# A change to a kernel

A Trainium2 kernel in raw Bass. Each change is traced through the code before it is run; then its result is given, and at the end why.

## The inputs

From the reference program:

~~~python
D_MODEL = 1024
BATCH = 1
SEQ = 1024
DEPTH = 2
N_META = 16
N_A_LAYERS = DEPTH // 2
N_B_LAYERS = DEPTH - N_A_LAYERS
POOL_WINDOWS = (2, 4, 8, 16)
N_POOL_GROUPS = len(POOL_WINDOWS)
POOL_GROUP_DIM = D_MODEL // N_POOL_GROUPS
HEAD_DIM = 64
N_Q_HEADS = D_MODEL // HEAD_DIM
N_KV_HEADS = max(1, N_Q_HEADS // 8)
GROUP = N_Q_HEADS // N_KV_HEADS
ATTN_DIM = N_Q_HEADS * HEAD_DIM
KV_DIM = N_KV_HEADS * HEAD_DIM
WINDOW = 128
BLOCK = 128
N_BUCKETS = 32
MAX_DISTANCE = 128
D_FF = (((8 * D_MODEL + 2) // 3 + 255) // 256) * 256
EPS = 1e-6
PAD_FRONT = (-N_META) % BLOCK
DEPTH_2 = 1
D_MIX = D_MODEL
D_A = D_MIX // 2
D_B = D_MIX - D_A
HEAD_A = 64
G_A = D_A // HEAD_A
HEAD_B = 64
H_B = D_B // HEAD_B
CHUNK = 128
DECAY_RANK = 64
ICLR_RANK = 64
LN_EPS = 1e-5
GN_EPS = 64e-5
ALPHA = (2 * DEPTH_2) ** 0.25
BETA = (8 * DEPTH_2) ** -0.25
N_COLS_A = 3 * D_A
N_COLS_B = 4 * D_B + DECAY_RANK + ICLR_RANK
N_COLS = N_COLS_A + N_COLS_B
_drawn_inputs = setup_inputs
def setup_inputs(seed=0):
    out = dict(first_inputs(seed))
    for name, value in second_inputs(seed + 1).items():
        if name != "x":
            out[name + "_2"] = value
    return out
def setup_inputs(seed=0):
    import zlib
    import numpy as np
    out = dict(_drawn_inputs(seed))
    spreads = {}
    factors = {'b_k': 24.984,
     'b_q': 3.522,
     'sinks': 8.0,
     'ln_v_g_2': 6.254,
     'ln_v_b_2': 28.554,
     'w_up_2': 4.854,
     'k_k_2': 25.876,
     'gn_g_2': 8.0,
     'gn_b_2': 42.921,
     'ln_b_2': 2.858,
     'b_spatial_2': 3.606}
    for name, (base, spread) in spreads.items():
        noise = np.random.default_rng([zlib.crc32(name.encode()), seed]).standard_normal(out[name].shape)
        drawn = base * np.exp(spread * noise) if base else spread * noise
        out[name] = __import__('jax').numpy.asarray(drawn.astype(out[name].dtype))
    for name, factor in factors.items():
        out[name] = (out[name] * factor).astype(out[name].dtype)
    return out
~~~

## The kernel

This version passes the check below. Parts that the changes do not touch are left out, as marked.

~~~python
import concourse.bass as bass
from concourse import mybir
from contextlib import ExitStack, contextmanager
from itertools import count, groupby
f32 = mybir.dt.float32
f32r = mybir.dt.float32r
ALU = mybir.AluOpType
ACT = mybir.ActivationFunctionType
P = 128
D = 1024
KC = D // P
SEQ = 1024
META = 16
NT = SEQ // P
TOK = META + SEQ
# ... lines 16 to 22 left out
PAD = P - META
NEG = -1e30
TILES_META = [(0, META)] + [(META + P * i, P) for i in range(NT)]
TILES_SEQ = [(P * i, P) for i in range(NT)]
SLICES_META = [(0, 348), (348, 346), (694, 346)]
# ... lines 28 to 79 left out
    same = (s // CHUNK) == (t // CHUNK)
# ... lines 81 to 123 left out
class Builder:
    def __init__(self, nc, ctx, ins, out):
        self.nc, self.ctx, self.ins, self.out = nc, ctx, ins, out
        self.eps = self.sb(ctx, "eps", [P, 1])
        self.ident = self.sb(ctx, "identity", [P, P])
        self.scopes = []
        self.first = self.sb(ctx, "first_weights", [P, 512])
# ... lines 131 to 134 left out
        self.Y = self.sb(ctx, "Y", [P, NT + 1, D])
# ... lines 136 to 141 left out
        first = self.first[:, :].rearrange("p (k f) -> p k f", f=P)
        return [first[:, 2 * i:2 * i + 2] for i in range(2)]
    def sb(self, ctx, name, shape, dt=f32, side="left"):
        return ctx.enter_context(self.nc.sbuf_tensor(name, shape, dt, side=side))
    def ps(self, ctx, name, shape, dt=f32):
# ... lines 147 to 167 left out
    def alloc_x(self, ctx, name, tokens, side="left"):
# ... lines 169 to 180 left out
def pool_stage(b, fetch, residual, store, post_gain, pre_gain, bias):
# ... lines 182 to 186 left out
    with b.stage() as ctx:
# ... lines 188 to 204 left out
        tp = b.ps(ctx, "pool_tp", [P, KC, P])
# ... lines 206 to 212 left out
        def cols(t):
# ... lines 214 to 220 left out
        with nc.Block() as block:
            @block.sync
            def _(sp):
# ... lines 224 to 228 left out
                def keep(t):
                    sp.wait_ge(s["x"], t + 1)
                    sp.dma_start(store[cols(t), :], b.Y[0:rows(t), t]).then_inc(s["stored"], 16)
# ... lines 232 to 241 left out
                sp.dma_start(b.ident[:, :], ins["cst"][:, C_ID:C_ID + P]).then_inc(s["gains"], 16)
# ... lines 243 to 266 left out
            def _(act):
                act.wait_ge(s["eps"], 1)
                def square(t, src, row, total, root):
# ... lines 270 to 272 left out
                    act.activation(st[0:r, row + 1, t:t + 1], st[0:r, row, t:t + 1], ACT.Sqrt, bias=b.eps[0:r], scale=1.0 / D).then_inc(s[root], 1)
# ... lines 274 to 278 left out
                for k in range(N + 5):
# ... lines 280 to 297 left out
                    if 0 <= t < N:
                        act.wait_ge(s["tp"], t + 1)
                        act.activation(b.XH[:, :, cols(t)], turned(t)[:, :, 0:rows(t)], ACT.Copy).then_inc(s["xh"], 1)
# ... lines 301 to 303 left out
            def _(dve):
# ... lines 305 to 307 left out
                def low(t):
                    if 0 <= t < N:
                        dve.wait_ge(s["xh"], t + 1)
                        dve.tensor_tensor(b.XL[:, :, cols(t)], turned(t)[:, :, 0:rows(t)], b.XH[:, :, cols(t)].bitcast(f32), ALU.subtract).then_inc(s["xl"], 1)
                inverted(0)
                inverted(1)
                for k in range(N + 5):
# ... lines 315 to 328 left out
                    if 0 <= t < N:
# ... lines 330 to 333 left out
                        if t >= 2:
                            dve.wait_ge(s["tp"], t - 1)
# ... lines 336 to 353 left out
            def _(pe):
# ... lines 355 to 360 left out
                for k in range(N + 4):
# ... lines 362 to 382 left out
                    if 0 <= t < N:
# ... lines 384 to 396 left out
                        last.then_inc(s["tp"], 1)
# ... lines 398 to 413 left out
class Tail:
    STEPS = 5
    def __init__(self, b, ctx, name, tiles, residual, store, post_gain, pre_gain=None, modulate=None, cols=None,
                 ready=None, junk=None, tp=None, sole=False, loads=2, slots=2, lag_2=2, lag_h=3, lag_l=None):
        self.b, self.tiles, self.residual, self.store = b, tiles, residual, store
# ... lines 419 to 421 left out
        self.cols = cols or (lambda t: slice(tiles[t][0], tiles[t][0] + tiles[t][1]))
        self.ready = ready or (lambda eng, t: None)
# ... lines 424 to 432 left out
        self.tp = tp if tp is not None else b.ps(ctx, name + "tp", [P, slots, KC, P])
# ... lines 434 to 465 left out
        s, Y, xn = self.s, self.b.Y, self.xn
# ... lines 467 to 477 left out
    def _square(self, act, t, row, total, root):
# ... lines 479 to 481 left out
        act.activation(st[0:r, row + 1, t:t + 1], st[0:r, row, t:t + 1], ACT.Sqrt, bias=self.b.eps[0:r], scale=1.0 / D).then_inc(self.s[root], 1)
    def scalar(self, act, k):
# ... lines 484 to 487 left out
        if 0 <= k - lag < self.N and not self.modulate:
# ... lines 489 to 491 left out
            if self.gpre is None:
                r = self.tiles[t][1]
                act.wait_ge(s["r2"], t + 1)
                if t >= 2:
                    act.wait_ge(s["tp"], t - 1)
                act.activation(self.xn[0:r, t % 2], self.b.Y[0:r, t], ACT.Copy, scale=self.st[0:r, 5, t:t + 1]).then_inc(s["xn"], 1)
        if 0 <= k - self.lag_h < self.N:
            t = k - self.lag_h
            for i, f in enumerate(self._halves(t)):
                act.wait_ge(s["tp"], t + i + 1)
                act.activation(self.b.XH[:, f, self.cols(t)], self.tp[:, t % self.slots, f, 0:self.tiles[t][1]], ACT.Copy).then_inc(s["xh"], 1)
    def vector(self, dve, k):
        s, st, Y, xn = self.s, self.st, self.b.Y, self.xn
# ... lines 505 to 527 left out
    def _low(self, dve, t):
        if 0 <= t < self.N:
            r, o = self.tiles[t][1], self.cols(t)
            for i, f in enumerate(self._halves(t)):
                dve.wait_ge(self.s["xh"], t + i + 1)
                dve.tensor_tensor(self.b.XL[:, f, o], self.tp[:, t % self.slots, f, 0:r], self.b.XH[:, f, o].bitcast(f32), ALU.subtract).then_inc(self.s["xl"], 1)
    def _second(self, dve, t):
        s, st, Y, xn = self.s, self.st, self.b.Y, self.xn
# ... lines 536 to 538 left out
        if self.modulate:
            dve.wait_ge(s["x"], t + 1)
            if t >= 2:
                dve.wait_ge(s["tp"], t - 1)
            dve.tensor_tensor(xn[0:r, t % 2], Y[0:r, t], self.scale[0:r], ALU.mult).then_inc(s["r2"], 1)
        else:
            dve.wait_ge(s["sd2"], t + 1)
            dve.reciprocal(st[0:r, 5, t:t + 1], st[0:r, 4, t:t + 1]).then_inc(s["r2"], 1)
            if self.gpre is not None:
                dve.wait_ge(s["r2"], t + 1)
                if t >= 2:
                    dve.wait_ge(s["tp"], t - 1)
# ... lines 551 to 553 left out
    def tensor(self, pe, t):
# ... lines 555 to 558 left out
        for half in self._halves(t):
            for f in range(half.start, half.stop):
                last = pe.transpose(self.tp[:, t % self.slots, f, 0:r], self.xn[0:r, t % 2, f * P:(f + 1) * P], self.b.ident[0:r, 0:r])
            last.then_inc(self.s["tp"], 1)
def ffn_stage(b, fetch, name, layer, tiles, slices, tail_lag, make_tail):
    nc, ins = b.nc, b.ins
    NS, NTL = len(slices), len(tiles)
# ... lines 566 to 570 left out
    wdn = ins["w_down"][layer]
    with b.stage() as ctx:
        rawd = b.sb(ctx, name + "rawd", [P, D])
        dH = b.sb(ctx, name + "dH", [P, 2, D], f32r)
        dL = b.sb(ctx, name + "dL", [P, 2, D], f32r)
        hH = b.sb(ctx, name + "hH", [P, 2, 2, TOK], f32r)
        hL = b.sb(ctx, name + "hL", [P, 2, 2, TOK], f32r)
        dn = b.ps(ctx, name + "dn", [P, 4, 512])
        w0H = b.sb(ctx, name + "w0H", [P, 2, KC, P], f32r)
        w0L = b.sb(ctx, name + "w0L", [P, 2, KC, P], f32r)
        with ExitStack() as early:
            w1H = b.sb(early, name + "w1H", [P, 2, KC, P], f32r)
            w1L = b.sb(early, name + "w1L", [P, 2, KC, P], f32r)
            raw = b.sb(early, name + "raw", [P, 2, KC, P])
            sg = b.sb(early, name + "sg", [P, 2, WMAX])
            hf = b.sb(early, name + "hf", [P, 2, WMAX])
            gu = b.ps(early, name + "gu", [P, 2, 2, 512])
# ... lines 588 to 594 left out
        def gate_src(q):
            return wgu[:, bass.ds(q, 1)].rearrange("p c k f -> p (c k) f")
        def up_src(q):
            return wgu[:, bass.ds(NQ + q, 1)].rearrange("p c k f -> p (c k) f")
        def down_src(q):
            return wdn[bass.ds(q * P, P), :]
        with nc.Block() as block:
# ... lines 602 to 688 left out
            def _(dve):
                def split_gate_up(q, slot, first=False):
                    if first:
                        for i in range(PIECES):
                            k = slice(2 * i, 2 * i + 2)
# ... lines 694 to 817 left out
QUARTER = 4 * P
def strassen_ffn(b, fetch, name, layer, off, NS, make_tail):
    nc, ins = b.nc, b.ins
    half = 512 + off // 2
# ... lines 822 to 826 left out
    wdn = ins["w_down"][layer]
    h_out = nc.dram_tensor(name + "hidden", [P, NQ, 2 * half], f32, kind="Internal").ap()
    fetched = 16 * b.fetched
    FIRST_TILE = 1 if off else 0
    with b.stage() as ctx:
        ps = b.ps(ctx, name + "ps", [P, 8, 512])
        with ExitStack() as early:
            with ExitStack() as plain:
                rawE_plain = b.sb(plain, name + "rawE_plain", [P, 8, QUARTER])
            lowE = b.sb(early, name + "lowE", [P, 8, QUARTER], f32r)
# ... lines 837 to 843 stand in the diff
        with ExitStack() as plain:
            ring_plain = b.sb(plain, name + "ring_plain", [P, R, 4, 512])
        ring = b.sb(ctx, name + "ring", [P, R, 4, 512], f32r)
        KB = b.sb(ctx, name + "kb", [P, HQ, 512])
        strips = b.sb(ctx, name + "strips", [P, 512]) if off else None
        Y = b.Y[:, :, :].rearrange("p t d -> p (t d)")
        rawO = Y[:, 0:8 * QUARTER].rearrange("p (s f) -> p s f", f=QUARTER)
        lowO = b.Y_rounded[:, 0:8 * QUARTER].rearrange("p (s f) -> p s f", f=QUARTER)
        highO = b.Y_rounded[:, 8 * QUARTER:15 * QUARTER].rearrange("p (s f) -> p s f", f=QUARTER)
# ... lines 853 to 858 stand in the diff
        s = {n: b.sem(ctx, name + n) for n in ("r0", "chi", "clo", "cls", "sv", "sh", "sl", "t", "hi", "lo", "prod", "cp", "c", "g1", "g2", "h", "chain",
                                               "ad", "h2", "l2", "pd", "ev", "acc", "last", "meta", "strips", "msum", "mout")}
        s_md = [b.sem(ctx, f"{name}md{p}") for p in range(2)]
        s_w = [[b.sem(ctx, f"{name}w{n}{p}") for n in "abc"] for p in range(2)]
        s_st = [[b.sem(ctx, f"{name}st{h}{p}") for h in range(2)] for p in range(2)]
        s_ld = [b.sem(ctx, f"{name}ld{r}") for r in range(R)]
        bank_a, bank_b = ((0, 1, 7, 2), (3, 4, 5, 6)) if off else ((4, 5, 6, 7), (0, 1, 2, 3))
        META_BANK = 6
        tp = ps[:, bank_b[0]:bank_b[0] + 4].rearrange("p (s c) (f t) -> p s (c f) t", s=2, t=P)
# ... lines 868 to 875 left out
        tail = make_tail(ctx, out_ready, tp)
        def group(g):
            return ps[:, NS * g:NS * (g + 1), 0:W]
# ... lines 879 to 892 left out
        PIECES_LO = (slice(0, 2), slice(2, 5, 2), slice(5, 7), slice(7, 8))
        PIECES_HI = (slice(0, 2), slice(2, 4), slice(4, 6), slice(6, 7))
        def src(q, upper, k):
            return wgu[:, bass.ds((NQ if upper else 0) + q, 1), QUARTER * k:QUARTER * (k + 1)].rearrange("p c f -> p (c f)")
        def src_both(q):
            return wgu[:, bass.ds(NQ + q, 1)].rearrange("p c (k f) -> p (c k) f", f=QUARTER)
        def hidden(q, i):
            return h_out[:, bass.ds(q, 1), half * i:half * (i + 1)].rearrange("p c t -> p (c t)")
        def hidden_tiles(q, i):
            return h_out[:, q, off + 512 * i:off + 512 * (i + 1)]
        def down(q, f):
            return wdn[P * q:P * (q + 1), 512 * f:512 * (f + 1)]
# ... lines 905 to 940 left out
        def sources(n):
            p, j = steps[n]
            both = [(slice(0, 2), ring_plain[:, n % R, 0:2])]
            if p in ("P5", "P6"):
                return [(slice(0, 1), KS[:, j:j + 1]), (slice(1, 2), KB[:, j:j + 1])]
            if p == "P1" and j >= R:
                return [(slice(0, 1), ring_plain[:, n % R, 0:1]), (slice(1, 2), KB[:, j:j + 1])]
# ... lines 948 to 961 left out
        with nc.Block() as block:
            @block.sync
            def _(sp):
                def fetch_a(q, par):
                    sp.dma_start(raw[par][:, 0], src(q, False, 0)).then_inc(s_w[par][0], 16)
                def fetch_b(q, par):
                    sp.dma_start(raw[par][:, 3:5], src_both(q)).then_inc(s_w[par][1], 16)
# ... lines 969 to 975 stand in the diff
                def body(i, par, m, first=False, more=True):
                    if more:
                        sp.wait_ge(s["prod"], 7 * i + 1)
                        fetch_a(i + 4, par)
                    if off and par == 0:
                        sp.wait_ge(s["meta"], m + 2)
# ... lines 982 to 991 left out
                for k in range(2):
                    sp.dma_start(raw[0][:, 6, 2 * P * k:2 * P * (k + 1)], wgu[:, 0, QUARTER + 2 * P * k:QUARTER + 2 * P * (k + 1)]).then_inc(s_w[0][2] if k else s["r0"], 16)
# ... lines 994 to 997 left out
                if off:
# ... lines 999 to 1035 left out
                if off:
# ... lines 1037 to 1060 left out
            def _(act):
# ... lines 1062 to 1081 left out
                def classical_silu(q):
                    for i in range(2):
# ... lines 1084 to 1086 left out
                        act.activation(tm[:, 0, 3 * i], group(CLASSICAL[q][i]), ACT.Silu).then_inc(s["g1"], 1)
                def sum_high(n, at):
                    act.wait_ge(s["sv"], at)
                    act.activation(sx[:, n, 0], sx_plain[:, n, 1], ACT.Copy).then_inc(s["sh"], 1)
                def body(i, par, first=0, more=True):
# ... lines 1092 to 1096 left out
                    act.activation(tm[:, par, 0], group(a_group(par)), ACT.Copy).then_inc(s["cp"], 1)
# ... lines 1098 to 1101 left out
                    act.activation(tm[:, par, 2], group(C_GROUP), ACT.Copy).then_inc(s["cp"], 1)
# ... lines 1103 to 1106 left out
                    if off:
                        act.wait_ge(s["meta"], half_of(i, par) + 2)
                    act.activation(tm[:, par, 1], group(a_group(par)), ACT.Copy).then_inc(s["cp"], 1)
# ... lines 1110 to 1113 left out
                    act.activation(tm[:, par, 0], tm[:, par, 0], ACT.Silu).then_inc(s["g1"], 1)
                    act.wait_ge(s["prod"], 7 * i + 7)
                    act.activation(tm[:, par, 3], group(a_group(par)), ACT.Silu).then_inc(s["g2"], 1)
# ... lines 1117 to 1135 left out
                act.activation(quarter(b.XH, 0, 1), tm[:, 1].rearrange("p a n w -> p a (n w)"), ACT.Copy).then_inc(s["sh"], 1)
# ... lines 1137 to 1151 left out
                def copies(first, banks, half_rows, feature, wait_tail=False):
                    for t in range(4):
                        act.wait_ge(s["pd"], 4 * first + t + 1)
                        act.activation(b.Y[:, FIRST_TILE + 4 * half_rows + t, 512 * feature:512 * (feature + 1)], ps[:, banks[t]], ACT.Copy).then_inc(s["ev"], 1)
# ... lines 1156 to 1158 left out
                done = {HQ + AHEAD: (HQ - 1, bank_a, 0, 0), 2 * HQ + AHEAD: (2 * HQ - 1, bank_b, 1, 1), 3 * HQ + AHEAD: (3 * HQ - 1, bank_a, 0, 1)}
                tails = 0
                for n in range(R - 1, len(steps)):
                    if n in done:
                        copies(*done[n])
                    if off and n == 2 * R:
                        act.wait_ge(s["meta"], N // 2 + 2)
# ... lines 1166 to 1172 stand in the diff
                        tails += 1
                    step_high(n)
                for t in range(4):
                    act.wait_ge(s["pd"], 4 * OUTER + t + 1)
                    act.activation(b.Y[:, FIRST_TILE + 4 + t, 0:512], ps[:, bank_a[t]], ACT.Copy).then_inc(s["last"], 1)
                    tail.scalar(act, tails + t)
                for k in range(tails + 4, tail.N + tail.STEPS):
                    tail.scalar(act, k)
            @block.vector
            def _(dve):
                def classical_low():
                    for k in range(2):
                        f = slice(2 * P * k, 2 * P * (k + 1))
                        dve.wait_ge(s["chi"], k + 1)
                        dve.tensor_tensor(low[0][:, 0, f], b.first[:, f], high[0][:, 0, f].bitcast(f32), ALU.subtract).then_inc(s["clo"], 1)
                    for k in range(2):
                        f = slice(2 * P * k, 2 * P * (k + 1))
# ... lines 1190 to 1198 left out
                def classical_hidden(q):
                    for i in range(2):
                        dve.wait_ge(s["g1"], 2 * q + i + 1)
                        dve.wait_ge(s["cls"], 4 * q + 3 + i)
                        if q:
                            dve.wait_ge(s_st[0][i], 16 * q)
                            if off:
                                dve.wait_ge(s["meta"], 1)
                        dve.tensor_tensor(tm[:, 0, 1 + i], tm[:, 0, 3 * i], group(CLASSICAL[q][2 + i]), ALU.mult).then_inc(s["h"], 1)
                s2 = tm[:, 1].rearrange("p a n w -> p a (n w)")
# ... lines 1209 to 1211 left out
                def combine(out, x, y, op, at):
                    dve.wait_ge(s["sv"], at)
# ... lines 1214 to 1236 left out
                def at(m, par):
                    return (16 * (m + 1) if par == 0 else 16 * (m + 2), 16 * (m + 2), 16 * (m + 2))
                def body(i, par, m, wait=True, more=True):
                    o = 1 - par
                    if more:
                        made_sums(o, i + 1, wait, *at(m + par, o))
# ... lines 1243 to 1246 left out
                    dve.tensor_tensor(tm[:, par, 1], tm[:, par, 1], group(C_GROUP), ALU.add).then_inc(s["c"], 1)
# ... lines 1248 to 1250 left out
                    dve.tensor_tensor(tm[:, par, 2], tm[:, par, 2], group(a_group(par)), ALU.add).then_inc(s["c"], 1)
# ... lines 1252 to 1254 left out
                    dve.tensor_tensor(tm[:, par, 0], tm[:, par, 0], group(C_GROUP), ALU.add).then_inc(s["c"], 1)
                    dve.wait_ge(s["g1"], 4 + i + 1)
                    dve.tensor_tensor(tm[:, par, 1], tm[:, par, 1], tm[:, par, 0], ALU.mult).then_inc(s["h"], 1)
                    dve.wait_ge(s["g2"], i + 1)
                    dve.tensor_tensor(tm[:, par, 2], tm[:, par, 2], tm[:, par, 3], ALU.mult).then_inc(s["h"], 1)
# ... lines 1260 to 1272 left out
                made_sums(0, 0, False, *at(0, 0))
# ... lines 1274 to 1297 left out
                def add_out(first, banks, half_rows, feature, ev):
                    for t in range(4):
# ... lines 1300 to 1302 left out
                        dve.tensor_tensor(y, y, ps[:, banks[t]], ALU.add).then_inc(s["acc"], 1)
                done = {4 * HQ + AHEAD: (4 * HQ - 1, bank_b, 0, 1, 8), 5 * HQ + AHEAD: (5 * HQ - 1, bank_a, 1, 1, 4), 6 * HQ + AHEAD: (6 * HQ - 1, bank_b, 0, 0, 0)}
# ... lines 1305 to 1315 left out
            def _(pe):
                def matmul3(o, wh, wl, xh, xl, first, last):
                    pe.matmul(o, wh, xh, start=first, stop=False, skip_group_check=True)
                    pe.matmul(o, wh, xl, start=False, stop=False, skip_group_check=True)
                    return pe.matmul(o, wl, xh, start=False, stop=last, skip_group_check=True)
                def classical_part(q, upper, i, ks):
                    for k in ks:
                        at_raw, at_high = ((0, 0), (6, 5), (3, 1), (4, 3))[2 * upper + k // 4]
                        f = slice(P * (k % 4), P * (k % 4 + 1))
                        for n in range(NS):
                            t = slice(half * i + W * n, half * i + W * (n + 1))
                            o = ps[:, NS * CLASSICAL[q][2 * upper + i] + n, 0:W]
                            mm = matmul3(o, high[q][:, at_high, f], low[q][:, at_raw, f], b.XH[:, k, t], b.XL[:, k, t], k == 0, k == KC - 1)
                    if ks[-1] == KC - 1:
                        mm.then_inc(s["cls"], 1)
# ... lines 1331 to 1337 stand in the diff
                        pe.wait_ge(s["clo"], k // 2 + 1)
                        for i in range(2):
                            classical_part(0, 0, i, (k, k + 1))
                    pe.wait_ge(s["clo"], 5)
                    classical_part(0, 1, 0, range(KC))
                    pe.wait_ge(s["g1"], 1)
                    classical_part(0, 1, 1, range(KC))
                def classical_second():
# ... lines 1346 to 1350 left out
                    if off:
                        pe.wait_ge(s_md[0], 16)
# ... lines 1353 to 1358 left out
                def meta_pair(m):
                    pe.wait_ge(s["h"], 4 * m + 7)
                    pe.wait_ge(s_md[0], 16 * (m + 2))
                    pe.wait_ge(s_md[1], 16 * (m + 2))
                    meta_down(0, 0, False)
                    meta_down(1, 2, False).then_inc(s["meta"], 1)
                def product(p, par, g, fresh):
                    xh, xl = operand(p)
                    for n in range(NS):
                        t = slice(W * n, W * (n + 1))
                        for k in range(4):
                            f = slice(P * k, P * (k + 1))
                            last = matmul3(ps[:, NS * g + n, 0:W], high[par][:, p, f], low[par][:, RAW[p], f], xh[:, k, t], xl[:, k, t], fresh and k == 0, k == 3)
                    last.then_inc(s["prod"], 1)
                def body(i, par, m, first=0):
# ... lines 1374 to 1386 left out
                    if off and first == 1:
                        pe.wait_ge(s["h"], 3)
                        pe.wait_ge(s_md[1], 16)
                        meta_down(0, 2, True).then_inc(s["meta"], 1)
                    elif off and par == 0:
# ... lines 1392 to 1407 left out
                def tile(n, t, bank, fresh, last):
                    r = n % R
                    f = slice(P * t, P * (t + 1))
                    ah, al = ring[:, r, 2, f], ring[:, r, 0, f]
                    bh, bl = ring[:, r, 3], ring[:, r, 1]
                    o = ps[:, bank]
                    pe.matmul(o, ah, bh, start=fresh, stop=False, skip_group_check=True)
                    pe.matmul(o, ah, bl, start=False, stop=False, skip_group_check=True)
                    return pe.matmul(o, al, bh, start=False, stop=last, skip_group_check=True)
                def emptied(p, t):
# ... lines 1418 to 1420 left out
                    if p == "P1" and off:
                        pe.wait_ge(s["c"], 3 * N)
                    if p == "P5":
                        pe.wait_ge(s["g2"], N)
                        if off:
# ... lines 1426 to 1435 left out
                for n in range(OUTER):
                    p, j = steps[n]
                    pe.wait_ge(s["l2"], split_at[n + 1])
                    for t in range(4):
                        if j == 0:
                            emptied(p, t)
                        bank = (bank_b if p in ("P5", "P3", "P2") else bank_a)[t]
                        tile(n, t, bank, j == 0 and p in ("P1", "P5", "P2"), j == HQ - 1).then_inc(s["pd"], 1)
# ... lines 1444 to 1456 stand in the diff
                for t in range(4):
                    for n in range(OUTER, len(steps)):
                        mm = tile(n, t, bank_a[t], False, n == len(steps) - 1)
                    mm.then_inc(s["pd"], 1)
                    if t == 2:
                        tail.tensor(pe, EARLY - 1)
                for t in range(EARLY, tail.N):
# ... lines 1464 to 1478 left out
def project_features(b, fetch, name, chunks, small, evac_act, evac_dve=None, raws=3, guests=(), banks=4, within=False):
    M = len(chunks)
    units = [(m, n, c0, w) for m in range(M) for n, (c0, w) in enumerate(chunks[m][1])]
    of = [[u for u in range(len(units)) if units[u][0] == m] for m in range(M)]
# ... lines 1483 to 1485 left out
    def ready(m):
# ... lines 1487 to 1489 left out
    def pair(i):
        return slice(2 * i, 2 * i + 2)
    with b.stage(within) as ctx:
# ... lines 1493 to 1495 left out
        pr = b.ps(ctx, name + "pr", [P, banks, 512])
# ... lines 1497 to 1507 left out
        with b.nc.Block() as block:
            @block.sync
            def _(sp):
# ... lines 1511 to 1514 left out
                for m in range(M):
                    if m >= raws:
                        sp.wait_ge(s["lo"], ready(m - raws))
# ... lines 1518 to 1563 left out
            def _(dve):
# ... lines 1565 to 1579 left out
                def split(m):
                    dve.wait_ge(s["hi"], ready(m))
# ... lines 1582 to 1601 left out
            def _(pe):
                done = s["dve"] if evac_dve else s["act"]
                for m in range(M):
                    for guest in guests:
                        guest.tensor(pe, m)
                    if m:
                        pe.wait_ge(s["lo"], ready(m))
# ... lines 1609 to 1625 left out
def project_tokens(b, fetch, name, weights, parts, small, evac, on_act=False, slots=2, raws=3, make_tail=None, order=None, side=None):
    order = order or list(range(parts))
    LAG = 3
    with b.stage() as ctx:
# ... lines 1630 to 1632 left out
        pr = b.ps(ctx, name + "pr", [P, 4, 512])
# ... lines 1634 to 1829 left out
        Y = b.Y[:, :, :].rearrange("p t d -> p (t d)")
# ... lines 1831 to 1873 left out
                dve.tensor_scalar(self.w[0][0:1, 512 * c:512 * (c + 1)], self.pm[:, c % 2], 1.0 if c // 2 == 1 else 0.0, None, ALU.add).then_inc(s["row"], 1)
# ... lines 1875 to 1921 left out
def attention_stage(b, KT, V, QT, bias_rows, sinks):
# ... lines 1923 to 1925 left out
    with b.stage() as ctx:
# ... lines 1927 to 1931 left out
        tp = b.ps(ctx, "attn_tp", [P, 2, 4, P])
        op = b.ps(ctx, "op", [P, 2, 512])
        s = {n: b.sem(ctx, "attn_" + n) for n in ("qk", "max", "nm", "dm", "exp", "es", "den", "rd", "pn", "tp", "pT", "pv", "xh", "xl", "mask")}
# ... lines 1935 to 1939 left out
        with nc.Block() as block:
            @block.tensor
            def _(pe):
                for k in range(LAST):
# ... lines 1944 to 1954 left out
                    if 3 <= k < U + 3:
# ... lines 1956 to 1962 left out
                        last.then_inc(s["tp"], 1)
# ... lines 1964 to 2017 left out
            def _(act):
                for k in range(1, LAST):
                    if k < U + 1:
# ... lines 2021 to 2023 left out
                        if u >= 4:
                            act.wait_ge(s["tp"], u - 3)
# ... lines 2026 to 2030 left out
                    if 3 <= k < U + 3:
                        u = k - 3
                        act.wait_ge(s["tp"], u + 1)
                        if u >= 2:
                            act.wait_ge(s["pv"], u - 1)
                        act.activation(pT[:, u % 2], tp[:, u % 2], ACT.Copy).then_inc(s["pT"], 1)
# ... lines 2037 to 2043 left out
def layer1_mixer(b, residual_out, x1, ada_rows, bias_table):
    ins = b.ins
    with b.stage() as ctx:
# ... lines 2047 to 2051 left out
        with b.stage() as c2:
# ... lines 2053 to 2068 left out
            def evac(act, m, n, c0, w, bank, _, u):
                cols = slice(P + c0, P + c0 + w) if c0 < SEQ else slice(PAD, P)
                if m == 0:
                    act.activation(KT[0:HD, 0, cols], bank[0:HD], ACT.Identity, bias=bk[0:HD]).then_inc(kvg.kv, 1)
                    act.activation(KT[HD:P, 1, cols], bank[HD:P], ACT.Identity, bias=bk[HD:P]).then_inc(kvg.kv, 1)
                    act.wait_ge(kvg.kv, 2 * n + 2)
                    return None
                if m == 1:
                    act.activation(VT[:, cols], bank, ACT.Identity, bias=bv[:, :]).then_inc(kvg.kv, 1)
# ... lines 2078 to 2129 left out
        row = lambda x, i: x[:, i].rearrange("p (g o) -> p g o", o=1).broadcast_to([P, NT * GA, HD])
        tiles = lambda x: x[:, :].rearrange("p (o f) -> p o f", o=1).broadcast_to([P, NT, DA])
# ... lines 2132 to 2174 left out
class GateGuest(Guest):
# ... lines 2176 to 2188 left out
        self.cols = b.sb(ctx, "gate_cols", [P, 5, 4])
# ... lines 2190 to 2213 left out
    def sync(self, sp, m):
        ins, s = self.b.ins, self.s
        if m == 1:
# ... lines 2217 to 2219 left out
            for i, n in enumerate(("a0_2", "k_k_2", "k_a_2", "r_k_2")):
                sp.dma_start(self.cols[:, i], ins[n]).then_inc(s["in"], 16)
# ... lines 2222 to 2241 left out
    def scalar_step(self, act, m):
        s, gp, cols = self.s, self.gp, self.cols
# ... lines 2244 to 2246 left out
        if 2 <= m < 6:
# ... lines 2248 to 2251 left out
            for h in range(2):
                act.activation(self.a[:, c, 512 * h:512 * (h + 1)], gp[:, 2 * h + 1], ACT.Sigmoid, bias=cols[:, 0, c:c + 1]).then_inc(s["rate"], 1)
# ... lines 2254 to 2263 left out
        if 3 <= m < 7:
# ... lines 2265 to 2269 left out
            act.activation(self.PB[:, 12 + c], self.PB[:, 4 + c], ACT.Copy, scale=cols[:, 1, c:c + 1]).then_inc(s["raw"], 1)
# ... lines 2271 to 2283 left out
    def vector(self, dve, m):
        s, gp, cols, PB = self.s, self.gp, self.cols, self.PB
        if m == 2:
            dve.wait_ge(s["in"], 176)
            dve.tensor_scalar(cols[:, 4], cols[:, 2], -1.0, 1.0, ALU.mult, ALU.add).then_inc(s["cols"], 1)
# ... lines 2289 to 2299 left out
        if 3 <= m < 7:
            c = m - 3
            dve.wait_ge(s["cols"], 1)
# ... lines 2303 to 2306 left out
            dve.scalar_tensor_tensor(self.part, self.a[:, c], cols[:, 2, c:c + 1], PB[:, 4 + c], ALU.mult, ALU.mult).then_inc(s["part"], 1)
            dve.wait_ge(s["raw"], c + 1)
            dve.wait_ge(s["part"], c + 1)
            dve.scalar_tensor_tensor(PB[:, 4 + c], PB[:, 4 + c], cols[:, 4, c:c + 1], self.part, ALU.mult, ALU.add).then_inc(s["key"], 1)
# ... lines 2311 to 2325 left out
        if 9 <= m < 13:
# ... lines 2327 to 2333 left out
            dve.scalar_tensor_tensor(self.staged[c % 2], PB[:, c], cols[:, 3, c:c + 1], PB[:, 4 + c], ALU.mult, ALU.mult).then_inc(s["rk"], 1)
# ... lines 2335 to 2417 left out
def recurrence_stage(b, PB, kk, ab, lw, tris, later):
# ... lines 2419 to 2423 left out
    with b.stage() as ctx:
# ... lines 2425 to 2440 left out
        S = b.sb(ctx, "S", [P, 4, H])
# ... lines 2442 to 2469 left out
        def at(e, q):
# ... lines 2471 to 2493 left out
        with nc.Block() as block:
# ... lines 2495 to 2695 left out
            def _(pe):
# ... lines 2697 to 2808 left out
                def chain(t, n):
# ... lines 2810 to 2821 left out
                    elif n in ("sa0", "sa1"):
# ... lines 2823 to 2827 left out
                        for c in range(4):
                            for e in range(2):
                                mm = pe.matmul(ch[at(e, q), head(e, c)], WT[rows(e), q, c], S[rows(e), c], start=True, stop=True)
                    elif n in ("st0", "st1"):
                        dd.wait(pe, t, f"sa{q}1")
                        for c in range(4):
                            for i, right in ((2, T[:, t % 3, 3]), (1, SA)):
                                for e in range(2):
                                    mm = pe.matmul(ch[rows(e), H * c:H * (c + 1)], T[at(e, q), t % 3, i, head(e, c)], right[at(e, q), head(e, c)], start=(i == 2), stop=(i == 1))
                    else:
                        da.wait(pe, t, "rk")
                        dd.wait(pe, t, "sx1" if q else "sa01")
                        for c in range(4):
                            for i, left in ((0, SA), (1, T[:, t % 3, 3])):
                                for e in range(2):
                                    mm = pe.matmul(yp[rows(e), P * c + H * q:P * c + H * (q + 1)], left[at(e, q), head(e, c)], RBK[at(e, q), t % 3, i, head(e, c)],
                                                   start=False, stop=(i == 1), skip_group_check=True)
# ... lines 2845 to 2888 left out
def recurrent_output(b, PB, bv, later, joined, gates):
    nc, ins = b.nc, b.ins
    y, gated = PB[:, 0:4], PB[:, 12:16]
    with b.stage() as ctx:
# ... lines 2893 to 2895 left out
        cols = b.sb(ctx, "gn_cols", [P, 2, 4])
        sq = b.sb(ctx, "gn_sq", [P, 8, 512])
        sd = b.sb(ctx, "gn_sd", [8, 2, 2, 512])
        pp = b.ps(ctx, "gn_ps", [P, 4, 512])
# ... lines 2900 to 2906 left out
        def sl(i):
            return i % 4, slice(512 * (i // 4), 512 * (i // 4 + 1))
        with nc.Block() as block:
            @block.sync
            def _(sp):
                sp.dma_start(ind[:, :, :], ins["cst"][:, C_IND:C_BACK].rearrange("p (f h) -> p f h", h=8)).then_inc(s["in"], 16)
                sp.dma_start(back[:, :, :], ins["cst"][0:8, C_BACK:C_TRIX64].rearrange("h (f p) -> h f p", p=P)).then_inc(s["in"], 16)
                sp.dma_start(cols[:, 0], ins["gn_g_2"]).then_inc(s["in"], 16)
                sp.dma_start(cols[:, 1], ins["gn_b_2"]).then_inc(s["in"], 16)
# ... lines 2916 to 2940 left out
            def _(act):
# ... lines 2942 to 2949 left out
                for i in range(8):
                    c, t = sl(i)
                    act.wait_ge(s["dve"], i + 1)
                    act.activation(y[:, c, t], y[:, c, t], ACT.Identity, bias=cols[:, 1, c:c + 1], scale=cols[:, 0, c:c + 1]).then_inc(s["aff"], 1)
# ... lines 2954 to 2971 left out
def join_stage(b, PB, a):
    nc = b.nc
    gate = PB[:, 12:16]
    with b.stage() as ctx:
        tp = b.ps(ctx, "join_tp", [P, 2, 4, P])
        s_tp, s_h, s_l, s_gh, s_gl = (b.sem(ctx, "join_" + n) for n in ("tp", "h", "l", "gh", "gl"))
        with nc.Block() as block:
            @block.tensor
            def _(pe):
                for t in range(NT):
                    if t >= 2:
                        pe.wait_ge(s_l, t - 1)
                    for c in range(4):
                        mm = pe.transpose(tp[:, t % 2, c], a[:, t, P * c:P * (c + 1)], b.ident[:, :])
                    mm.then_inc(s_tp, 1)
            @block.scalar
            def _(act):
                for t in range(NT):
# ... lines 2990 to 2993 left out
                    act.activation(b.XH[:, 0:4, P * t:P * (t + 1)], tp[:, t % 2], ACT.Copy).then_inc(s_h, 1)
            @block.vector
            def _(dve):
                for t in range(NT):
# ... lines 2998 to 3002 left out
                    o = (slice(None), slice(0, 4), slice(P * t, P * (t + 1)))
                    dve.tensor_tensor(b.XL[o], tp[:, t % 2], b.XH[o].bitcast(f32), ALU.subtract).then_inc(s_l, 1)
class FinalTail:
# ... lines 3006 to 3008 left out
    def __init__(self, b, ctx, x, out, ready):
        self.b, self.x, self.out, self.ready = b, x, out, ready
        self.rx = b.sb(ctx, "fin_x", [P, self.XS, 512])
        self.z = b.sb(ctx, "fin_z", [P, 2, D])
        self.g = b.sb(ctx, "fin_g", [P, D])
        self.be = b.sb(ctx, "fin_b", [P, D])
# ... lines 3015 to 3019 left out
        self.pieces = [(t, slice(0, D)) for t in range(NT - 1)] + [(NT - 1, slice(512 * h, 512 * (h + 1))) for h in range(2)]
# ... lines 3021 to 3023 left out
    def sync(self, sp):
        s, N = self.s, len(self.pieces)
        for u in range(2 * NT + 5):
# ... lines 3027 to 3032 left out
            if i >= 0:
                t, cols = self.pieces[i]
                sp.wait_ge(s["o"], i + 1)
                sp.dma_start(self.out[0, P * t:P * (t + 1), cols], self.b.Y[:, t, cols]).then_inc(s["out"], 16)
# ... lines 3037 to 3039 left out
    def scalar(self, act, k):
# ... lines 3041 to 3043 left out
        if k < NT:
# ... lines 3045 to 3049 left out
            for t, cols in self.pieces:
                if t == k:
                    act.activation(self.z[:, t % 2, cols], self.b.Y[:, t, cols], ACT.Identity, bias=self.sd[:, 2, t:t + 1], scale=self.sd[:, 1, t:t + 1]).then_inc(s["c"], 1)
# ... lines 3053 to 3059 left out
    def vector(self, dve, k):
# ... lines 3061 to 3066 left out
        for i, (t, cols) in enumerate(self.pieces):
            if t == k - 1:
                dve.wait_ge(s["c"], i + 1)
                dve.tensor_tensor(z[:, t % 2, cols], z[:, t % 2, cols], self.g[:, cols], ALU.mult).then_inc(s["n"], 1)
                dve.wait_ge(s["n"], i + 1)
                dve.tensor_tensor(self.b.Y[:, t, cols], z[:, t % 2, cols], self.be[:, cols], ALU.add).then_inc(s["o"], 1)
# ... lines 3073 to 3079 left out
def second_block(b, x4, ada_rows, right):
    nc, ins = b.nc, b.ins
    gate = ada_rows[0, 2 * D:3 * D]
# ... lines 3083 to 3085 left out
    PB = b.sb(left, "PB", [P, NB, SEQ])
    bonus_out = nc.dram_tensor("bonus", [P, 4, SEQ], f32, kind="Internal").ap()
    gate_out = nc.dram_tensor("gates", [P, 3, SEQ], f32, kind="Internal").ap()
# ... lines 3089 to 3091 left out
    with ExitStack() as ctx:
        bv = b.sb(ctx, "bonus_in", [P, 4, SEQ])
# ... lines 3094 to 3096 left out
        gates = b.sb(ctx, "gates_in", [P, 3, SEQ])
        a = b.Y[:, 0:4].rearrange("p a (t f) -> p (a t) f", f=DA)
        recurrent_output(b, PB, bv, (gates[:, :, :], gate_out), (a, out_a), [gates[:, c] for c in range(3)] + [b.Y[:, NT]])
    with ExitStack() as right:
        b.alloc_x(right, "b3", SEQ, "right")
# ... lines 3102 to 3104 left out
        project_tokens(b, lambda sp: None, "w_out_", ins["w_out_2"], 2, [(gate_rows, rows_of(gate))],
                       lambda dve, c, t, bank: dve.tensor_tensor(b.Y[:, t, 512 * c:512 * (c + 1)], bank, gate_rows[:, 512 * c:512 * (c + 1)], ALU.mult),
                       make_tail=lambda ctx, ready: FinalTail(b, ctx, x4, b.out, ready))
def program(nc, ins, out):
    with ExitStack() as ctx:
        b = Builder(nc, ctx, ins, out)
        b.s_first = b.sem(ctx.enter_context(b.stage()), "first_weights")
        meta, x = ins["meta_tokens"], ins["x"]
        with ExitStack() as first:
            b.alloc_x(first, "b1", TOK, "right")
            bias_table = BiasTable(b)
            pool_stage(b, lambda sp: fetch_gate(b, sp, 0), lambda t: meta if t == 0 else x[0, P * (t - 1):P * t, :], b.res[0], ins["norm_mix_post"][0], ins["norm_ffn_pre"][0], bias_table)
            def fetch_keys(sp):
# ... lines 3118 to 3126 stand in the diff
            shift, scale1 = (ada_rows[0, D * i:D * (i + 1)] for i in range(2))
            strassen_ffn(b, lambda sp: b.fetch_first(sp, ins["w_in_2"][0:P, 512:1024]), "f1", 1, 0, 1, lambda ctx, ready, tp: Tail(
                b, ctx, "p3", TILES_SEQ, lambda t: x3[P * t:P * (t + 1), :], x4, ins["norm_ffn_post"][1], modulate=(scale1, shift), lag_2=1, lag_h=2, lag_l=3, ready=ready, tp=tp))
            second_block(b, x4, ada_rows, first)
def kernel(**inputs):
    import concourse.bacc as bacc
# ... lines 3133 to 3136 left out
    out = nc.dram_tensor("out", (1, SEQ, D), f32, kind="ExternalOutput").ap()
# ... lines 3138 to 3140 left out
~~~

## The check

Each version is built for the chip and then run in the instruction-level simulator with its race detector on. The run must end, and the outputs must be finite and agree with the reference within bounds. A version can fail by a data race, a semaphore race, a deadlock, NaN or inf, wrong values, a read of memory that it has not written, or a refusal by the build. The simulator fills memory that was never written with NaN and refuses most reads of bytes that still belong to an earlier tile.

## Change 1, to the kernel above

~~~diff
--- before.py
+++ after.py
@@ -837,7 +837,7 @@
             highE = b.sb(early, name + "highE", [P, 7, QUARTER], f32r)
             b.sb(early, name + "gap", [P, 512])
             tm = b.sb(early, name + "tm", [P, 2, 4, NS, W])
-            md = b.sb(early, name + "md", [P, 2, D]) if off else None
+            md_odd = b.sb(early, name + "md", [P, D]) if off else None
             with ExitStack() as plain:
                 sx_plain = b.sb(plain, name + "sx_plain", [P, 3, 2, 4, half])
             sx = b.sb(early, name + "sx", [P, 3, 2, 4, half], f32r)
@@ -853,6 +853,7 @@
         raw, low, high = (rawE_plain[:, :, :], rawO), (lowE[:, :, :], lowO), (highE[:, :, :], highO)
         xh_flat = b.XH_plain[:, :, :].rearrange("p k t -> p (k t)")
         xl_flat = b.XL_plain[:, :, :].rearrange("p k t -> p (k t)")
+        md = (Y[:, 15 * QUARTER:15 * QUARTER + D], md_odd[:, :]) if off else None
         KS = xh_flat[:, 0:HQ * 512].rearrange("p (j f) -> p j f", f=512)
         KA = xl_flat[:, 0:HQ * 512].rearrange("p (j f) -> p j f", f=512)
         stg = tuple(x[:, HQ * 512:(HQ + R) * 512].rearrange("p (r f) -> p r f", f=512) for x in (xh_flat, xl_flat))
@@ -969,7 +970,7 @@
                 def fetch_c(q, par):
                     sp.dma_start(raw[par][:, 6], src(q, False, 1)).then_inc(s_w[par][2], 16)
                 def fetch_down(q, par):
-                    sp.dma_start(md[:, par], wdn[bass.ds(q * P, P), :]).then_inc(s_md[par], 16)
+                    sp.dma_start(md[par], wdn[bass.ds(q * P, P), :]).then_inc(s_md[par], 16)
                 def store(q, par, i, n):
                     sp.wait_ge(s["h"], n + i + 1)
                     sp.dma_start(hidden(q, i), tm[:, par, 1 + i].rearrange("p n w -> p (n w)")).then_inc(s_st[par][i], 16)
@@ -1166,7 +1167,7 @@
                         for x in range(4):
                             act.activation(strips[32 * x:32 * x + META], ps[32 * x:32 * x + META, META_BANK], ACT.Copy).then_inc(s["strips"], 1)
                         for x in range(2):
-                            act.wait_ge(s["msum"], x + 1)
+                            act.wait_ge(s["msum"], x + 3)
                             act.activation(b.Y[0:META, 0, 512 * x:512 * (x + 1)], ps[0:META, bank_b[x]], ACT.Copy).then_inc(s["mout"], 1)
                     if n >= P4_FIRST + R - FIRST_TILE and tails < EARLY:
                         tail.scalar(act, tails)
@@ -1331,7 +1332,7 @@
                 def meta_down(par, strip, first):
                     for x in range(2):
                         at = 32 * (strip + x)
-                        mm = pe.matmul(ps[at:at + META, META_BANK], tm[:, par, 1, 0, 0:META], md[:, strip // 2, 512 * x:512 * (x + 1)], start=first, stop=True, skip_group_check=True)
+                        mm = pe.matmul(ps[at:at + META, META_BANK], tm[:, par, 1, 0, 0:META], md[strip // 2][:, 512 * x:512 * (x + 1)], start=first, stop=True, skip_group_check=True)
                     return mm
                 def classical_first():
                     for k in range(0, KC, 2):
@@ -1444,13 +1445,13 @@
                     if off and n == 1:
                         meta_pair(N // 2 - 1)
                     if off and n == R:
-                        for x in range(2):
-                            for y in range(2):
+                        pe.wait_ge(s["strips"], 4)
+                        for y in range(2):
+                            if y:
+                                pe.wait_ge(s["msum"], 2)
+                            for x in range(2):
                                 at = slice(32 * x + 64 * y, 32 * x + 64 * y + META)
-                                if y == 0:
-                                    pe.wait_ge(s["strips"], 4)
-                                mm = pe.matmul(ps[0:META, bank_b[x]], b.ident[at, at], strips[at], start=(y == 0), stop=(y == 1))
-                            mm.then_inc(s["msum"], 1)
+                                pe.matmul(ps[0:META, bank_b[x]], b.ident[at, at], strips[at], start=(y == 0), stop=(y == 1)).then_inc(s["msum"], 1)
                     if n >= OUTER - 3 - FIRST_TILE:
                         tail.tensor(pe, n - (OUTER - 3 - FIRST_TILE))
                 pe.wait_ge(s["l2"], split_at[-1])
@@ -3118,9 +3119,9 @@
                 b.fetch_first(sp, ins["w_k"].rearrange("(k p) f -> p k f", p=P)[:, 0:4])
                 sp.dma_start(b.gains_kv[:, :], ins["gains_kv"]).then_inc(b.s_first, 16)
                 b.fetched += 1
-            ffn_stage(b, fetch_keys, "f0", 0, TILES_META, SLICES_META, 2, lambda ctx, ready: Tail(
+            strassen_ffn(b, fetch_keys, "f0", 0, META, 2, lambda ctx, ready, tp: Tail(
                 b, ctx, "p1", TILES_META, lambda t: b.res[0][TILES_META[t][0]:TILES_META[t][0] + TILES_META[t][1], :], b.res[1], ins["norm_ffn_post"][0], lag_2=1, lag_h=2, lag_l=3,
-                cols=lambda t: slice(P * (t - 1), P * t) if t else slice(SEQ, TOK), ready=ready))
+                cols=lambda t: slice(P * (t - 1), P * t) if t else slice(SEQ, TOK), ready=ready, tp=tp))
             ada_rows = nc.dram_tensor("ada_rows", [1, 3 * D], f32, kind="Internal").ap()
             layer1_mixer(b, b.res[1], b.res[2], ada_rows, bias_table)
             x3, x4 = b.res[2], b.res[3]
~~~

### Trace

1. The hunks.
- Hunk 1: the `early` tensor `md` [P, 2, D] becomes `md_odd` [P, D].
- Hunk 2: `md` becomes a pair: `Y[:, 7680:8704]` (flat columns of `b.Y`) and `md_odd`.
- Hunk 3: `fetch_down` writes `md[par]`, semaphore `s_md[par]`.
- Hunk 4: the ScalarE copy of `ps[0:META, bank_b[x]]` waits for `msum >= x + 3` instead of `x + 1`.
- Hunk 5: `meta_down` reads `md[strip // 2]`.
- Hunk 6: the strip-sum matmuls run y outer, x inner, each incrementing `msum`, with a TensorE wait `msum >= 2` before y = 1.
- Hunk 7: layer 0 calls `strassen_ffn` with `off = META`, `NS = 2` instead of `ffn_stage`.

2. What becomes live. The only call before the change is `strassen_ffn(..., "f1", 1, 0, 1, ...)`, so every `if off` branch runs for the first time. Constants: `half = 512 + 8 = 520`; `t = slice(half * i + W * n, ...)` with NS = 2 implies W = 260. D_FF = 2816, NQ = 22. `classical` covers chunks 0 and 1 and `fetch_a(i + 4, par)` prefetches two ahead, which suggests N = 20; the defining line is left out.

3. Space. The `early` scope per partition, in bytes: lowE 16384 (rawE_plain is freed first and aliases it), highE 14336, gap 2048, tm 2·4·2·260·4 = 16640, md_odd 4096, sx 3·2·4·520·4 = 49920; sum 103424. Resident: Y 9·1024·4 = 36864, XH and XL 2·8·1040·4 = 66560, first 2048, ident 512, eps at least 4; sum 105988. Printed total 209412. The Trainium skill, SBUF — State Buffer, gives about 208 KiB usable. Margin about 3400. With the old `md` of 8192 the total is 213508, over that; the halving brings it under. `gains_kv` is allocated in lines left out, so this margin may be partly spent. The later scope (ring R·8192, KB, strips 2048, Tail) depends on R and HQ, which are not printed.

4. `md[0]` inside Y. Y has 9216 flat columns. `rawO`/`lowO` take 0..4095, `highO` 4096..7679, `md[0]` 7680..8703. No overlap, in bounds. It spans tile 7 columns 512..1023 and tile 8 columns 0..511. The DMA writes it under the name `b.Y` and the matmul reads it under the same name as f32, with `tm` also f32, so both operands match.

5. Does the first `fetch_down` overwrite Y while `pool_stage` still stores it? `rawO` is written by DMA into Y at the same point of the stage; the `keep` stores count on `s["stored"]`, whose final wait is left out.

6. Do later writes to Y tiles 7 and 8 collide with reads of `md[0]`? The last read is `meta_pair(N // 2 - 1)` at step n = 1 of the down phase. `copies` writes tile `FIRST_TILE + 4 * half_rows + t`. The first call (half_rows 0) writes tiles 1..4, columns below 5120. The second, `(2 * HQ - 1, bank_b, 1, 1)`, writes tiles 5..8, columns 512..1023: tile 7 there is flat 7680..8191, inside `md[0]`. It waits `pd >= 4 * (2 * HQ - 1) + t + 1`, incremented by matmuls issued long after `meta_pair`. The Trainium skill, TensorE: Matmul & The Clock Gate, states matmuls start and end in program order, so the read is finished. In addition ScalarE has passed `act.wait_ge(s["meta"], N // 2 + 2)` at n = 2R if 2R precedes that step. The final copy to tile 8 columns 0..511 comes later still.

7. Refill of `md[par]`. Sync waits `meta >= m + 2` before the refetch at par 0. `meta` counts: one in `classical_second` (DVE waits `meta >= 1`), one at `first == 1`, then one per pair, ending at 2 + N/2 = 12, equal to `N // 2 + 2`. `s_md`: first use waits 16, pair m waits `16 * (m + 2)` on each, one semaphore per slot. The fetch sites in lines 982 to 991 are left out.

8. `md_odd` outlives `early`? `meta_pair(9)` reads `tm` and `md_odd` at n = 1, while `ring`, `KB`, `strips` reuse early's bytes. Offsets: lowE 0..16383, highE ..30719, gap ..32767, tm 32768..49407, md_odd 49408..53503. Ring slot r starts at 8192·r: slots 0..3 end at 32767, exactly at the end of `gap`; slots 4 to 6 would cover tm and md_odd. With R = 4, KB begins at 32768 instead. ScalarE's loop starts at `R - 1`; who first writes those bytes and after which wait is in lines left out. Shrinking `md` moves only `sx` down by 4096, with `sx_plain` freed just before, so the two still alias.

9. Meta accumulation. `meta_down` writes bank 6, partitions 0, 32, 64, 96, 16 rows each. `meta_down(0, 2, True)` starts quadrants 2 and 3; the start for strip 0 is unprinted. `start` clears bits per bank and written quadrant, so the groups are independent. With `off`, `bank_b = (3, 4, 5, 6)` includes bank 6; P5 first writes it after `emptied`, whose `off` lines 1426 to 1435 are left out. P1 uses `bank_a = (0, 1, 7, 2)`, clear of bank 6.

10. Hunk 6 by hand. TensorE waits `strips >= 4`, met after the four ScalarE copies at n = 2R. y = 0: x = 0, `at` 0:16 to bank 3, msum 1; x = 1, `at` 32:48 to bank 4, msum 2, both `start`. Different row tiles, different banks. Wait `msum >= 2`. y = 1: `at` 64:80 adds to bank 3, msum 3; `at` 96:112 adds to bank 4, msum 4. The Trainium skill, PSUM — Partial Sum Buffer, says different row tiles may not write one bank together; the wait separates 0:16 from 64:80 and 32:48 from 96:112. Strips 0 and 2 are column half 0, strips 1 and 3 half 1, matching `at = 32 * (strip + x)`. `ident[at, at]` is a 16×16 identity with the same start partition as `strips[at]`.

11. Readers. ScalarE waits 3 for bank 3 and 4 for bank 4, each after that bank's last write; reading bank 3 overlaps only the write to bank 4. All `msum` increments come from TensorE in order, so each value has one meaning. Other waits on `msum` are not printed; P5 presumably gates on `mout`, whose count is unchanged.

12. Deadlock? TensorE blocks after step n = R until ScalarE reaches loop index 2R. ScalarE must first run `step_high` for R−1..2R−1. The loop starting at R − 1 suggests index n serves a step about R − 1 earlier or a slot freed by step n − R; index 2R − 1 then needs TensorE step R − 1 or R at most, both finished. `copies` at HQ + AHEAD needs `pd` of step HQ − 1 and would block only if HQ + AHEAD <= 2R; with HQ near 11 that needs R >= 6. The values are not printed.

13. Tail. `tp` covers banks 3..6 as two slots; nine tiles, early tail steps shifted by `FIRST_TILE`. Tile 0 of Y is written via `mout`; `out_ready` is left out. `fetch_keys` and `b.fetched` reach `fetched = 16 * b.fetched` as before.

14. Weighing. No printed line shows a fault. The riskiest new access is the ScalarE write of Y tile 7, columns 512..1023, over `md[0]`, closed by `act.wait_ge(s["pd"], 4 * first + t + 1)` with in-order matmuls; the bank sharing of the strip sums is closed by `pe.wait_ge(s["msum"], 2)`. Open risks: the margin of about 3400 bytes, the reuse of `tm` and `md_odd` bytes, and unprinted `off` branches. The forecast is a pass, with moderate confidence.

Verdict before the run: it passes the check (chance of passing: 57 in 100).

### Result

The version passed the check. It also gave the right result on a Trainium2 chip.

## Why change 1 passed

A near version failed with a data race:

~~~text
PsumBankConflict: PSUM bank conflict (core 0): PE WRITE(f0ps) and the earlier PE WRITE(f0ps) both use PSUM bank 3, partitions 0-31, and nothing orders them: the earlier instruction is PE instruction #4291 and engine PE is only synchronized with PE instructions through #4278. PSUM collision: two Tensor Engine matmuls from different row tiles (stationary operands at SBUF partitions 0 and 64, tiling mode 32x32) write the same PSUM bank quadrant (partitions 0-15 and 0-15) without ordering. The PE array runs different row tiles of one tiling mode concurrently; on trn2 this is NRT error 1004 (PSUM_COLLISION) at 4 or more fp32 columns per matmul and silently wrong sums at 1-2 columns.
[cut]
~~~

From that version to this one:

~~~diff
--- before.py
+++ after.py
@@ -1168,5 +1168,5 @@
                             act.activation(strips[32 * x:32 * x + META], ps[32 * x:32 * x + META, META_BANK], ACT.Copy).then_inc(s["strips"], 1)
                         for x in range(2):
-                            act.wait_ge(s["msum"], x + 1)
+                            act.wait_ge(s["msum"], x + 3)
                             act.activation(b.Y[0:META, 0, 512 * x:512 * (x + 1)], ps[0:META, bank_b[x]], ACT.Copy).then_inc(s["mout"], 1)
                     if n >= P4_FIRST + R - FIRST_TILE and tails < EARLY:
@@ -1446,11 +1446,11 @@
                         meta_pair(N // 2 - 1)
                     if off and n == R:
-                        for x in range(2):
-                            for y in range(2):
+                        pe.wait_ge(s["strips"], 4)
+                        for y in range(2):
+                            if y:
+                                pe.wait_ge(s["msum"], 2)
+                            for x in range(2):
                                 at = slice(32 * x + 64 * y, 32 * x + 64 * y + META)
-                                if y == 0:
-                                    pe.wait_ge(s["strips"], 4)
-                                mm = pe.matmul(ps[0:META, bank_b[x]], b.ident[at, at], strips[at], start=(y == 0), stop=(y == 1))
-                            mm.then_inc(s["msum"], 1)
+                                pe.matmul(ps[0:META, bank_b[x]], b.ident[at, at], strips[at], start=(y == 0), stop=(y == 1)).then_inc(s["msum"], 1)
                     if n >= OUTER - 3 - FIRST_TILE:
                         tail.tensor(pe, n - (OUTER - 3 - FIRST_TILE))
~~~

The weakest place is the strip sum, which runs for the first time now that layer 0 passes `off = META`. Each of `bank_b[0]` = 3 and `bank_b[1]` = 4 takes two matmuls into `ps[0:META, bank_b[x]]`, with stationary operands `b.ident[at, at]` starting at partitions 0 and 64 for bank 3, and 32 and 96 for bank 4.

The rule comes from the Trainium skill, PSUM — Partial Sum Buffer, and the message states it too: different row tiles of one tiling mode may not write one bank quadrant together, and queue order does not separate them.

The near version ran x outer, y inner, with no wait between y = 0 and y = 1. The message names bank 3, output partitions 0-15 and stationary partitions 0 and 64: the x = 0 pair. Those lines stood in the earlier passing kernel, where the only call had `off` = 0 and never emitted them.

Here `pe.wait_ge(s["msum"], 2)` holds both y = 1 matmuls until both y = 0 matmuls have completed. Adjacent unordered matmuls go to different banks. `msum` now reaches 4, so `act.wait_ge(s["msum"], x + 3)` reads bank 3 at 3 and bank 4 at 4. The old `x + 1` would allow reading half sums (not run).

The trace in hindsight. Step 10 decided it: it names the row-tile rule and the closing wait; step 11 adds the readers' wait values. The sums 103424, 105988 and 209412 recount. Step 14 ranked the `md[0]` overlap first; the only fault a run shows is the strip-sum bank conflict.

Steps 3, 5, 7, 8, 9, 11 and 13 rested on left-out lines; N = 20 in step 2 and the `R - 1` reading in step 12 were guesses. The pass settles space, the reuse of `tm` and `md_odd` bytes and the deadlock doubt in the simulator; the chip run also gave the right result.

To carry over. When a change turns on matmuls of one tiling mode that accumulate into one PSUM bank quadrant from stationary operands at different start partitions, check for a wait or an explicit drain on TensorE between them. Then recount every reader's wait value against the new number of increments.
